# A change to a kernel

A Trainium2 kernel in raw Bass. Each change is traced through the code before it is run; then its result is given, and at the end why.

## The inputs

From the reference program:

~~~python
D_MODEL = 2048
BATCH = 1
SEQ = 512
DEPTH = 1
DEC_BATCH = 8
DEC_SEQ = 1
PAST_LEN = 256
PAGE_SIZE = 128
HEAD_DIM = 128
N_HEADS = D_MODEL // 256
N_KV = N_HEADS // 4
GQA_R = N_HEADS // N_KV
D_NSA = N_HEADS * HEAD_DIM
D_GM = D_MODEL // 2
SGU_GROUPS = D_GM // 128
SGU_GW = D_GM // SGU_GROUPS
CHUNK = 128
CMP_LEN = 32
CMP_STRIDE = 16
SEL_LEN = 64
N_SEL = 16
WINDOW = 512
N_BUCKETS = 32
MAX_DIST = 128
D_FF = 4 * D_MODEL
QBLOCK = 128
EPS = 1e-6
NEG = -1e30
FORCE = 1e6
N_IN = 2 * D_GM + D_NSA + 3 * 2 * N_KV * HEAD_DIM + 3 * N_HEADS + 2 * D_MODEL
kernel_name = 'hybrid_gmlp_nsa_decode_step'
_drawn_inputs = setup_inputs
def setup_inputs(seed: int = 0) -> dict:
    key = jax.random.key(seed)
    ks = jax.random.split(key, 32)
    n_pages = PAST_LEN // PAGE_SIZE
    n_pool = (5 * DEC_BATCH * n_pages) // 4
    win_buf = min(WINDOW, PAST_LEN)
    nrm = lambda k, shape, scale: jax.random.normal(k, shape, jnp.float32) * scale
    gain = lambda k, shape: 1.0 + 0.02 * jax.random.normal(k, shape, jnp.float32)
    page_table = jax.random.permutation(ks[0], n_pool)[:DEC_BATCH * n_pages]
    page_table = page_table.reshape(DEC_BATCH, n_pages).astype(jnp.int32)
    return {
        'x_prompt': nrm(ks[1], (BATCH, SEQ, D_MODEL), 1.0),
        'x_sample': nrm(ks[2], (DEC_BATCH, DEC_SEQ, D_MODEL), 1.0),
        'cache_cmp_kv': nrm(ks[3], (DEPTH, n_pool, PAGE_SIZE, 2, N_KV, HEAD_DIM), 1.0),
        'cache_sel_kv': nrm(ks[4], (DEPTH, n_pool, PAGE_SIZE, 2, N_KV, HEAD_DIM), 1.0),
        'state_win_kv': nrm(ks[5], (DEPTH, DEC_BATCH, win_buf, 2, N_KV, HEAD_DIM), 1.0),
        'page_table': page_table,
        'rel_bias': nrm(ks[6], (N_BUCKETS, N_HEADS), 0.5),
        'g_mix_norm': gain(ks[7], (DEPTH, D_MODEL)),
        'w_in': nrm(ks[8], (DEPTH, D_MODEL, N_IN), D_MODEL ** -0.5),
        'g_sgu': gain(ks[9], (DEPTH, D_GM)),
        'w_sgu': nrm(ks[10], (DEPTH, SGU_GROUPS, CHUNK, CHUNK), 0.5 * CHUNK ** -0.5),
        'b_sgu': 1.0 + nrm(ks[11], (DEPTH, SGU_GROUPS, CHUNK), 0.1),
        'g_q': gain(ks[12], (DEPTH, HEAD_DIM)),
        'g_k': gain(ks[13], (DEPTH, 3, HEAD_DIM)),
        'pos_cmp_k': nrm(ks[14], (DEPTH, CMP_LEN, HEAD_DIM), 0.1),
        'w_cmp_k': nrm(ks[15], (DEPTH, CMP_LEN, HEAD_DIM, HEAD_DIM), (CMP_LEN * HEAD_DIM) ** -0.5),
        'pos_cmp_v': nrm(ks[16], (DEPTH, CMP_LEN, HEAD_DIM), 0.1),
        'w_cmp_v': nrm(ks[17], (DEPTH, CMP_LEN, HEAD_DIM, HEAD_DIM), (CMP_LEN * HEAD_DIM) ** -0.5),
        'w_proj_gmlp': nrm(ks[18], (DEPTH, D_GM, D_MODEL), D_GM ** -0.5),
        'w_proj_nsa': nrm(ks[19], (DEPTH, D_NSA, D_MODEL), D_NSA ** -0.5),
        'w_out': nrm(ks[20], (DEPTH, D_MODEL, D_MODEL), D_MODEL ** -0.5),
        'g_mlp_norm': gain(ks[21], (DEPTH, D_MODEL)),
        'w_up': nrm(ks[22], (DEPTH, D_MODEL, D_FF), D_MODEL ** -0.5),
        'w_down': nrm(ks[23], (DEPTH, D_FF, D_MODEL), D_FF ** -0.5),
    }
def setup_inputs(seed=0):
    import zlib
    import numpy as np
    out = dict(_drawn_inputs(seed))
    spreads = {}
    factors = {'g_mix_norm': 2.73,
     'g_sgu': 2.832,
     'g_q': 8.0,
     'g_k': 8.0,
     'pos_cmp_k': 8.0,
     'g_mlp_norm': 3.158}
    for name, (base, spread) in spreads.items():
        noise = np.random.default_rng([zlib.crc32(name.encode()), seed]).standard_normal(out[name].shape)
        drawn = base * np.exp(spread * noise) if base else spread * noise
        out[name] = jnp.asarray(drawn.astype(out[name].dtype))
    for name, factor in factors.items():
        out[name] = (out[name] * factor).astype(out[name].dtype)
    return out
~~~

## The kernel

This version passes the check below. Parts that the changes do not touch are left out, as marked.

~~~python
from contextlib import ExitStack, contextmanager
import numpy as np
import concourse.bass as bass
from concourse import mybir
F32 = mybir.dt.float32
F32R = mybir.dt.float32r
I32 = mybir.dt.int32
ALU = mybir.AluOpType
ACT = mybir.ActivationFunctionType
P = 128
D_MODEL, SEQ, DEC, PAST, PAGE = 2048, 512, 8, 256, 128
HD, NH, NKV, REP = 128, 8, 2, 4
D_GM, GRP, D_FF = 1024, 8, 8192
CMP_LEN, STRIDE = 32, 16
N_POOL = 20
EPS = 1e-6
NEG = -1e30
NB = 32
TOK = SEQ + DEC
HT = TOK // 2
KT = D_MODEL // P
CH = 4
CK = KT // CH
CW = CK * P
MB = D_MODEL // P
NCH = SEQ // P
NPG = PAST // PAGE
U_CMP, U_KV, U_Q, U_VU, U_GATE = 0, 4, 12, 20, 36
# ... lines 29 to 34 left out
KP = KT // 2
# ... lines 36 to 58 left out
def whole(g, n):
    return type(g) is int and g == n
# ... lines 61 to 75 left out
        earlier = parts_of(g)[:parts_of(g).index(n)]
# ... lines 77 to 98 left out
    def previous(self, steps=1):
# ... lines 100 to 125 left out
W_USED = W_ALL
CJ = 8
W_PAIR = W_ALL // 2 + 1
NREL = 640
N_GATE = 3 * NH
X_SEL, X_WIN = 32, 64
# ... lines 132 to 137 stand in the diff
    def did(self, ins):
        ins.then_inc(self.sem, 1)
        self.local += 1
        self.n = self.n + 1
        self.eng.wait_ge(self.sem, self.n)
    @contextmanager
    def loop(self, first, last, per):
        with self.eng.Fori(first, last) as i:
            before, start = self.local, self.n
            self.n = start + (i - first) * per
            yield i
            assert self.local - before == per, (self.local - before, per)
        self.local = before + per * (last - first)
        self.n = start + per * (last - first)
def build(nc, t):
    with ExitStack() as ctx:
# ... lines 154 to 159 left out
        def at(name, shape, offset, dt=F32):
            assert offset % 32 == 0, name
            size = 4 * int(np.prod(shape[1:]))
            assert offset + size <= nc.sbuf_usable_end, (name, offset + size - nc.sbuf_usable_end)
            return nc.alloc_sbuf_tensor_at(name, shape, dt, offset=offset)
# ... lines 165 to 175 left out
        small = new("small", [P, 192])
        f1 = top[0]
        ident = new("ident", [P, P])
        z = new("z", [P, 2, TOK])
        na = new("na", [P, TOK])
# ... lines 181 to 184 left out
        a_hi = new("a_hi", [P, KT, TOK], F32R)
        a_lo = new("a_lo", [P, KT, TOK], F32R)
# ... lines 187 to 192 left out
        mx = small[:, 0:3]
        mn = small[:, 4:7]
        ls = small[:, 8:11]
        rl = small[:, 12:15]
        k_ss = small[:, 16:24]
        k_a = small[:, 24:32]
        k_r = small[:, 32:40]
        k_q = small[:, 40:48]
        k_rs = small[:, 48:56]
        minus_half = small[:, 56:64]
        w00 = small[:, 64:72]
# ... lines 204 to 209 stand in the diff
        k_t = new("k_t", [P, 4, TOK])
        v_row = new("v_row", [P, 4, NCH, HD])
        kc_t = new("kc_t", [P, NKV, W_USED])
        vc_t = new("vc_t", [P, NKV, W_USED])
        vc_p = new("vc_p", [P, NKV, HD])
        gates = new("gates", [P, NCH + 1, N_GATE])
# ... lines 216 to 220 left out
        u_t = at("u_t", [P, GRP, TOK], r1)
        v_t = at("v_t", [P, GRP, TOK], r1 + 4 * GRP * TOK)
        r1b = r1 + 8 * GRP * TOK
# ... lines 224 to 232 stand in the diff
        pages = new("pages", [P, 2, NPG, 512])
        r2_end = top[0]
        stage = at("stage", [P, 4, 512], r2 + 8192)
        vx_s = at("vx_s", [X_ROWS, NKV, HD], r2)
        pt_s = at("pt_s", [P, 64], r2 + 3072)
# ... lines 238 to 246 stand in the diff
        z_first = at("z_first", [P, 2, TOK], r3 + 4 * TOK)
        d_cmp = at("d_cmp", [P, 2, NKV, CJ // 2, W_PAIR - 1], r3 + 4 * TOK)
        s_cmp = [at("s_cmp", [P, CJ // 2, HD], r3 + 4 * TOK + 8 * NKV * (CJ // 2) * (W_PAIR - 1))[:, :, :],
                 q_t[:, NH - 1, 0:(CJ // 2) * HD].rearrange("p (j d) -> p j d", d=HD)]
# ... lines 251 to 256 left out
        vr_g = new("vr_g", [P, NCH, P])
        toep = new("toep", [P, SEQ])
        q_h = new("q_h", [P, SEQ])
# ... lines 260 to 297 left out
        mm = nc.alloc_psum_tensor("mm", [P, 4, 512], F32)
        aux = nc.alloc_psum_tensor("aux", [P, 4, 512], F32)
# ... lines 300 to 308 left out
        a_ready = sem("a_ready")
# ... lines 310 to 323 left out
        norm_base = sem("norm_base")
        last_squared, x2_added = sem("last_squared"), sem("x2_added")
        norm_guess = sem("norm_guess")
        z_made = mm_read
# ... lines 328 to 335 left out
        toep_loaded = sem("toep_loaded")
# ... lines 337 to 365 left out
        smp_out, smp_read = sem("smp_out"), sem("smp_read")
# ... lines 367 to 370 left out
        scored, s_max, s_exp, probs = sem("scored"), sem("s_max"), sem("s_exp"), sem("probs")
        p_turned, pt_sel_made, pt_made = sem("p_turned"), sem("pt_sel_made"), sem("pt_made")
        pads_set = sem("pads_set")
        u_mixed = sem("u_mixed")
        aux3_made, aux3_read = sem("aux3_made"), sem("aux3_read")
        g_tanh = sem("g_tanh")
        g_stored = [sem(f"g_stored{n}") for n in range(2)]
# ... lines 378 to 394 left out
        def carry(eng):
            if eng is nc.vector:
                eng.memset(small[:, 170:171], 0.0)
            else:
                eng.tensor_tensor(small[:, 171:172], ones[:, 0:1], ones[:, 0:1], ALU.mult)
        def num(u):
# ... lines 401 to 406 stand in the diff
            return w_raw[:, 2 * u[1] + c // 2, (c % 2) * CW:(c % 2 + 1) * CW]
        def pair(v):
            return mm[:, 2 * v:2 * v + 2, 0:HT]
# ... lines 410 to 443 left out
            return 2 * p.g + (p.q // 2 - 2)
        def x2_of(j, p):
            if type(j) is int and j == KP - 1:
# ... lines 447 to 452 stand in the diff
            return 5 + h + (1 if h >= NH // 2 else 0)
        block = ctx.enter_context(nc.Block())
        @block.sync
        def _(sp_):
# ... lines 457 to 475 left out
            def load(src, n):
                sp_.dma_start(w_raw[:, n, :], src).then_inc(ff_loaded[n], 16)
# ... lines 478 to 535 left out
        def _(pe):
            def unit(u, ah, al, ready, need, hooks=(), before=None, projections=False,
                     first_hook=None, among=None):
                n = num(u)
                if first_hook:
                    first_hook()
                for c in range(CH):
                    pe.wait_ge(lo_split, 4 * n + c + 1)
                    pe.wait_ge(ready, need(c))
                    if projections:
                        v = c // 2
                        if c % 2 == 0:
                            pe.wait_ge(mm_read, 2 * n - U_PROJ - 1 + v)
                    else:
                        v = u[1]
                        if c == 0 and type(n) is int and n < 4:
                            pe.wait_ge(first_read, n - 1)
                        elif c == 0:
                            pe.wait_ge(mm_read, before(u) if before else n - 1)
                    first = c % 2 == 0 if projections else c == 0
                    final = c % 2 == 1 if projections else c == CH - 1
                    for k in range(CK):
                        kt = CK * c + k
                        wh, wl = w_hi[:, c, k * P:(k + 1) * P], w_lo[:, c, k * P:(k + 1) * P]
                        for w, a, part in ((wh, ah, 0), (wh, al, 1), (wl, ah, 2)):
                            for h in range(2):
                                last = pe.matmul(mm[:, 2 * v + h, 0:HT], w, a[:, kt, h * HT:(h + 1) * HT],
                                                 start=first and k == 0 and part == 0,
                                                 stop=final and k == CK - 1 and part == 2)
                        if k == CK - 1:
                            last.then_inc(chunk_done, 1)
                        if among:
                            among(c, k)
                    if c < len(hooks) and hooks[c]:
                        hooks[c]()
# ... lines 571 to 733 left out
            def smp_turn_probs(b):
                def go():
                    pe.wait_ge(smp_probs, b + 1)
                    i8 = ident[0:NH, 0:NH]
                    for br in range(2):
                        for k in range(NPG):
                            dst, src = aux[:, 0, (2 * br + k) * NH:(2 * br + k + 1) * NH], sp[:, br, k * P:(k + 1) * P]
# ... lines 741 to 747 left out
            def smp_attend(n, first, last):
# ... lines 749 to 751 left out
                for i in range(first, last):
                    g, j = divmod(i, PER)
                    o, h = aux[:, 1, REP * g:REP * (g + 1)], slice(j * NH + REP * g, j * NH + REP * (g + 1))
                    if j < PER - 1:
                        ins = pe.matmul(o, stage[:, j, (NKV + g) * HD:(NKV + g + 1) * HD], pt_s[0:P, h],
                                        start=j == 0, stop=False)
                    else:
                        ins = pe.matmul(o, vx_s[:, g, :], pt_s[0:X_ROWS, h], start=False, stop=True)
                if last == NKV * PER:
                    ins.then_inc(smp_out, 1)
# ... lines 762 to 772 left out
                         lambda: (smp_values(0)(), smp_turn_keys(0)())])
            with pe.Fori(1, DEC - 1) as b:
                smp_pair(b, [None, smp_values(b), smp_turn_keys(b)], among=attend_among(b))
# ... lines 776 to 820 stand in the diff
                return go
# ... lines 822 to 840 stand in the diff
                         projections=True)
            late = lambda u: num(u) + MB - 1
            with pe.Fori(0, MB // 2) as i:
                for p in range(2):
                    unit((U_OUT // 2 + i, p), b_hi, b_lo, b_ready, x_need, before=late)
# ... lines 846 to 871 left out
            def up_part(p):
# ... lines 873 to 875 left out
                for b in range(2):
                    pe.wait_ge(ff_lo, p.e + b + 1)
                    if whole(p.g, 0):
                        pe.wait_ge(norm_base, N_NORM_X2 + 1)
# ... lines 880 to 965 left out
        def _(act):
# ... lines 967 to 975 left out
            def beside(u, jobs=(), first=None):
                if first:
                    first()
                for c in range(CH):
                    hi(after(u), c)
                    if c < len(jobs) and jobs[c]:
                        jobs[c]()
# ... lines 983 to 1035 left out
            def rows_out(n):
                act.wait_ge(z_made, n + 1)
                src = z_first[:, n, 0:SEQ] if n < 2 else z[:, n % 2, 0:SEQ]
# ... lines 1039 to 1049 left out
            def wg_hi():
                act.wait_ge(wg_loaded, 16)
                run(wg_parts[:, :, 0:N_GATE], wg_raw[:, :, :], ACT.Copy).then_inc(wg_hi_made, 1)
            def gates_tanh():
                act.wait_ge(gz_made, 1)
                run(gz[:, :, :], gz[:, :, :], ACT.Tanh, scale=0.5).then_inc(gz_tanh, 1)
# ... lines 1056 to 1060 left out
            for h in range(NH):
                n = U_Q + h
                jobs = [None, (lambda: guess(n_norm_q(h - 1))) if h else (lambda: (wg_hi(), v_rows(3))), None, None]
# ... lines 1064 to 1069 left out
            def smp_exps(b):
                act.wait_ge(smp_max, b + 1)
                for n, w in enumerate((PAST + 1, PAST + 1, W_SAMPLE)):
                    last = run(sp[:, n, 0:w], sp[:, n, 0:w], ACT.Exp, bias=mn[0:NH, n:n + 1],
                               accum_out=ls[0:NH, GATE_OF[n]:GATE_OF[n] + 1])
                last.then_inc(smp_exp, 1)
            def smp_ks_in(b):
                act.wait_ge(smp_kturned, 2 * b + 1)
                run(ks_t[:, :, 0:PAST], aux[:, 0, :].rearrange("p (g k) -> p g k", g=NKV), ACT.Copy,
                    scale=g_k[:, 1:2]).then_inc(smp_ks, 1)
            def gelu(b, p, dst):
# ... lines 1081 to 1090 stand in the diff
                beside((U_VU // 2 + b, 1), [lambda: smp_exps(b)])
                gelu(b, 1, u_t)
            beside((U_VU // 2, 0), [lambda: guess(n_norm_q(NH - 1)), None, None, lambda: smp_ks_in(0)])
            smp_pair(0)
            with act.Fori(1, DEC - 1) as b:
                beside((U_VU // 2 + b, 0), [None, None, lambda: smp_ks_in(b)])
                smp_pair(b)
            act.wait_ge(toep_stored, 16)
# ... lines 1099 to 1117 stand in the diff
                src = u_t[:, kt, :] if kt < GRP else q_t[:, kt - GRP, :]
                run(a_hi[:, kt, :], src, ACT.Copy).then_inc(act_hi, 1)
# ... lines 1120 to 1146 stand in the diff
                run(dst, src, func).then_inc(act_hi, 1)
            with act.Fori(0, MB // 2) as i:
                for p in range(2):
                    beside((U_PROJ // 2 + i, p))
                    split_hi(1 + 2 * i + p, b_hi[:, 2 * i + p, :], cm[:, :])
            def operands_hi(j):
# ... lines 1153 to 1156 left out
                run(at_t[:, j, 0:A_HALF], ops[:, :, :].rearrange("p a b -> p (a b)"), ACT.Copy).then_inc(at_hi, 1)
            def ff_hi_in(p, k, free=None):
# ... lines 1159 to 1163 left out
                run(hi_of(p, k), source(p, k), ACT.Copy).then_inc(ff_hi, 1)
# ... lines 1165 to 1173 left out
            act.wait_ge(mm_read, U_OUT + 2 * MB - 1)
            act.wait_ge(chunk_done, CH * UNITS)
# ... lines 1176 to 1181 left out
            act.wait_ge(mm_read, U_OUT + 2 * MB)
            run(nx[:, 1, :], x2_15[:, :], ACT.Square).then_inc(last_squared, 1)
            act.wait_ge(at_src, 5 * KP - 1)
            run(at_t[:, KP - 1, T2 * HT:A_HALF], ops_15[:, T2, :], ACT.Copy).then_inc(at_hi, 1)
# ... lines 1186 to 1212 left out
            def hidden_hi(g, r, n):
# ... lines 1214 to 1219 left out
                src = hid[r][:, :, :] if n == 0 else t_of(g, r)[:, :, :]
# ... lines 1221 to 1313 left out
        def _(dve):
# ... lines 1315 to 1320 left out
            def beside(u, jobs=(), first=None):
                if first:
                    first()
                for c in range(CH):
                    lo(after(u), c)
                    if c < len(jobs) and jobs[c]:
                        jobs[c]()
# ... lines 1328 to 1336 left out
            def scale_out(u, dst):
                dve.wait_ge(chunk_done, CH * num(u) + CH)
                dve.tensor_tensor(halves(dst), pair(u[1]), halves(rstd[:, :]), ALU.mult).then_inc(mm_read, 1)
# ... lines 1340 to 1557 left out
            def smp_result(n):
                dve.wait_ge(smp_out, n)
                carry(nc.vector)
                dve.tensor_copy(q_t[:, :, bass.ds(SEQ - 1 + n, 1)].rearrange("p h o -> p (h o)"), aux[:, 1, 0:NH]
                                ).then_inc(smp_read, 1)
# ... lines 1563 to 1583 left out
            def v_scaled(first, last):
                for g in range(first, last):
                    dve.scalar_tensor_tensor(v_t[:, g, :], v_t[:, g, :], g_sgu[:, g:g + 1], nr[:, :],
                                             ALU.mult, ALU.mult)
            def v_norm():
                newton(N_NORM_V, nr[:, :])
                dve.wait_ge(z_read, 2 * GRP)
                v_scaled(0, 1)
            def v_norm_end():
                v_scaled(GRP - 2, GRP - 1)
                dve.scalar_tensor_tensor(v_t[:, GRP - 1, :], v_t[:, GRP - 1, :], g_sgu[:, GRP - 1:GRP], nr[:, :],
                                         ALU.mult, ALU.mult).then_inc(v_normed, 1)
            def smp_gating():
                dve.wait_ge(v_normed, 1)
                dve.wait_ge(gm_loaded, 32)
                for g in range(GRP):
                    last = dve.tensor_scalar(na[:, DEC * g:DEC * (g + 1)], v_t[:, g, SEQ:TOK], w00[:, g:g + 1],
                                             b_bc[:, g, 0:1], ALU.mult, ALU.add)
# ... lines 1602 to 1680 stand in the diff
                    m = 2 * i + p
                    u = (U_PROJ // 2 + i, p)
                    n = num(u)
# ... lines 1684 to 1688 left out
                    dve.wait_ge(chunk_done, CH * n + CH)
                    dve.tensor_tensor(halves(cb[:, :]), pair(1), halves(g_in[:, p, 1, :]), ALU.mult).then_inc(mm_read, 1)
                    dve.wait_ge(mm_read, 2 * n - U_PROJ + 2)
                    dve.tensor_tensor(cm[:, :], ca[:, :], cb[:, :], ALU.add).then_inc(act_src, 1)
# ... lines 1693 to 1696 left out
            def scale(j, p, dst):
                dve.wait_ge(mm_read, U_OUT + MB + 2 * j + p + 1)
# ... lines 1699 to 1718 left out
            def x2_sum(i, p):
                u = (U_OUT // 2 + i, p)
                dve.wait_ge(x_in_loaded[p], 16 * i + 16)
                dve.wait_ge(chunk_done, CH * num(u) + CH)
                dve.tensor_tensor(halves(x2_of(i, p)), pair(p), halves(x2_of(i, p)), ALU.add).then_inc(mm_read, 1)
# ... lines 1724 to 1972 left out
        def _(pool):
# ... lines 1974 to 2020 left out
            def load_stage(b, kv, loaded):
                cut = slice(kv * NKV * HD, (kv + 1) * NKV * HD)
# ... lines 2023 to 2027 left out
            for n in range(2, 2 * CMP_LEN // CJ):
                pool.wait_ge(cmp_used, n - 1)
                load_w_cmp(n)
                if n == 2 * CMP_LEN // CJ - 2:
                    pool.wait_ge(gates_made, 1)
                    pool.dma_start(gate_d, gates[P - DEC:P, NCH, :]).then_inc(gate_stored, 16)
# ... lines 2034 to 2036 left out
            def smp_pair(b, ahead):
# ... lines 2038 to 2047 left out
                pool.tensor_tensor(acc_v[:, :], acc_v[:, :], sq[:, :], ALU.add).then_inc(v_acc, 1)
            pool.wait_ge(cmp_used, 2 * CMP_LEN // CJ)
# ... lines 2050 to 2056 left out
            pool.wait_ge(smp_read, DEC)
            pool.memset(pt_cmp[:, :], 0.0).then_inc(pads_set, 1)
# ... lines 2059 to 2062 left out
            pool.affine_select(out=wm[:, :, :], in_=wm[:, :, :], compare_op=ALU.is_ge, fill=0.0, base=0,
                               pattern=[[0, GRP], [1, P]], channel_multiplier=-1).then_inc(w_masked, 1)
            pool.wait_ge(v_normed, 1)
            pool.dma_start(t["v_t"], v_t[:, :, SEQ - P:TOK]).then_inc(v_stored, 16)
            with steps.loop(0, MB, 2) as m:
                for p in range(2):
                    pool.wait_ge(g_tanh, 2 * m + p + 1)
# ... lines 2070 to 2076 stand in the diff
            with pool.Fori(0, MB // 2) as i:
                for p in range(2):
                    pool.wait_ge(mm_read, U_PROJ + 2 * (2 * i + p) - 2)
                    pool.dma_start(g_in[:, p, :, :], merge_d.rearrange("(m t) p n -> m p t n", t=2)[2 * i + p]
                                   ).then_inc(g_loaded[p], 16)
            pool.wait_ge(mm_read, U_OUT + MB)
            pool.wait_ge(b_ready, MB)
# ... lines 2084 to 2086 left out
            def x2_spill(i, p):
                m = 2 * i + p
                pool.wait_ge(mm_read, U_OUT + MB + m + 1)
# ... lines 2090 to 2100 left out
                pool.tensor_tensor(acc_x[:, :], acc_x[:, :], x_sq[:, :], ALU.add).then_inc(x2_squared, 1)
# ... lines 2102 to 2112 left out
            for p in range(2):
                pool.wait_ge(x2_stored[p], 16 * (MB // 2))
# ... lines 2115 to 2167 left out
    def blocks(w, rows=KT):
# ... lines 2169 to 2226 left out
    order = {"cmp": [0, 1, 2, 3], "sel": [4, 6, 5, 7], "win": [8, 10, 9, 11]}
# ... lines 2228 to 2235 left out
~~~

## The check

Each version is built for the chip and then run in the instruction-level simulator with its race detector on. The run must end, and the outputs must be finite and agree with the reference within bounds. A version can fail by a data race, a semaphore race, a deadlock, NaN or inf, wrong values, a read of memory that it has not written, or a refusal by the build. The simulator fills memory that was never written with NaN and refuses most reads of bytes that still belong to an earlier tile.

## Change 1, to the kernel above

~~~diff
--- before.py
+++ after.py
@@ -132,6 +132,15 @@
 X_ROWS = X_WIN + 1
 def seen(i):
     return (P * (i + 1) - CMP_LEN) // STRIDE + 1
+BLOCKS = ((0, 3), (1, 2))
+SEL, WIN, CMP = range(3)
+IN_BANK = ((((False, SEL),), ((False, WIN),), ((True, SEL), (True, WIN), (False, CMP), (True, CMP))),
+           (((False, CMP), (False, SEL)), ((True, CMP), (False, WIN)), ((True, SEL), (True, WIN))))
+def score_place(w, small, branch):
+    short = P * (BLOCKS[w][0] + 1)
+    if branch == CMP:
+        return (2, 384 if small else 256) if w == 0 else (1 if small else 0, 384)
+    return (2, short * branch) if small else (branch, 0)
 class Steps:
     def __init__(self, eng, sem):
         self.eng, self.sem, self.n, self.local = eng, sem, 0, 0
@@ -204,6 +213,10 @@
         v_new = small[:, 80:112].rearrange("p (s b) -> p s b", s=4)
         gs_row = small[0:NH, 112:136].rearrange("p (b j) -> p b j", b=DEC)
         vs_tmp = small[:, 136:144]
+        mx_p = small[:, 176:182]
+        mn_p = small[:, 182:188]
+        ls_p = small[:, 0:6]
+        rl_p = small[:, 8:14]
         qm = small[:, 144:160].rearrange("p (g h) -> p g h", g=NKV)
         zone = top[0]
         q_t = new("q_t", [P, NH, TOK])
@@ -224,9 +237,9 @@
         ks_t = at("ks_t", [P, NKV, PAST + 4], r1b)
         kw_t = at("kw_t", [P, NKV, PAST + 4], r1b + 2080)
         sp = at("sp", [NH, 3, PAST + 4], r1b + 4160)
-        p_s = at("p_s", [P, SEQ], r1b)
-        p_w = at("p_w", [P, SEQ], r1b + 2048)
-        p_c = at("p_c", [P, 32], r1b + 4096)
+        p_long = at("p_long", [P, 2, SEQ], r1b)
+        p_short = at("p_short", [P, 2, SEQ // 2], r1b + 4096)
+        p_c = at("p_c", [P, NCH, 32], r1b + 6144)
         assert r1b + 8192 <= r1_end
         r2 = top[0]
         w_cmp = new("w_cmp", [P, 2, CJ, HD])
@@ -238,9 +251,10 @@
         junk = at("junk", [P, 8, HD], r2 + 4096)
         wm = at("wm", [P, GRP, P], r2)
         b_bc = at("b_bc", [P, GRP, P], r2 + 4096)
-        pt_sel = at("pt_sel", [P, NCH, P], r2 + 8192)
-        pt_win = at("pt_win", [P, NCH, P], r2 + 10240)
-        pt_cmp = at("pt_cmp", [P, P], r2 + 12288)
+        pt_long = at("pt_long", [P, 2, NCH, P], r2 + 8192)
+        pt_short = at("pt_short", [P, 2, 2, P], r2 + 12288)
+        pt_cmp = at("pt_cmp", [P, 2, P], r2 + 14336)
+        assert r2 + 15360 <= r2_end
         r3 = top[0]
         sq = new("sq", [P, TOK])
         acc_v = new("acc_v", [P, TOK])
@@ -401,6 +415,16 @@
             return 2 * u[0] + u[1]
         def after(u):
             return (u[0], 1) if u[1] == 0 else (u[0] + 1, 0)
+        def score_tile(w, small, branch, width, rows=P):
+            n, o = score_place(w, small, branch)
+            return aux[0:rows, n, o:o + width]
+        def probs_of(w, small, branch):
+            i = BLOCKS[w][0 if small else 1]
+            if branch == CMP:
+                return p_c[:, i, 0:seen(i)]
+            return (p_short if small else p_long)[:, branch, 0:P * (i + 1)]
+        def turned_of(small, branch):
+            return (pt_short if small else pt_long)[:, branch, :, :]
         def straight(n):
             return (n // 2, n % 2)
         def raw(u, c):
@@ -447,6 +471,10 @@
                 return (x2_14, x2_15)[p][:, :]
             return x_home[:, j, p * TOK:(p + 1) * TOK]
         GATE_OF = (1, 2, 0)
+        def softmax_order(w):
+            return [(n, small, br) for n in range(3) for small, br in IN_BANK[w][n]]
+        def sum_of(small, branch):
+            return (0 if small else 3) + GATE_OF[branch]
         CONSTS = 16 * 3
         N_NORM_K, N_NORM_C, N_NORM_V, N_NORM_X2 = 1, 9, 14, 15
         def n_norm_q(h):
@@ -776,45 +804,59 @@
             smp_pair(DEC - 1, [None, smp_values(DEC - 1), smp_turn_keys(DEC - 1)],
                      lambda: (norm_sum(N_NORM_V, acc_v, (v_acc, GRP), 2), smp_attend(DEC, 0, NKV * PER)),
                      attend_among(DEC - 1))
-            def scores(g, h, i):
+            def scores(g, h, w):
                 def go():
-                    a = NCH * h + i
+                    a = 2 * h + w
                     pe.wait_ge(q_copied, h + 1)
-                    pe.wait_ge(pt_sel_made, a)
-                    pe.wait_ge(pt_made, a)
-                    qi = q_h[:, P * i:P * (i + 1)]
-                    pe.matmul(aux[:, 0, 0:P * (i + 1)], qi, k_t[:, g, 0:P * (i + 1)], start=True, stop=True)
-                    pe.wait_ge(smp_read, DEC)
-                    pe.matmul(aux[:, 1, 0:P * (i + 1)], qi, k_t[:, 2 + g, 0:P * (i + 1)], start=True, stop=True)
-                    pe.wait_ge(norm_base, N_NORM_V + 1)
-                    pe.matmul(aux[:, 2, 0:seen(i)], qi, kc_t[:, g, 0:seen(i)], start=True, stop=True
-                              ).then_inc(scored, 1)
+                    if not whole(a, 0):
+                        pe.wait_ge(pt_sel_made, a)
+                        pe.wait_ge(pt_made, a)
+                    for n in range(3):
+                        if n == 1:
+                            pe.wait_ge(smp_read, DEC)
+                        if n == 2:
+                            pe.wait_ge(norm_base, N_NORM_V + 1)
+                        for small, br in IN_BANK[w][n]:
+                            i = BLOCKS[w][0 if small else 1]
+                            keys = kc_t[:, g, 0:seen(i)] if br == CMP else k_t[:, 2 * br + g, 0:P * (i + 1)]
+                            last = pe.matmul(score_tile(w, small, br, seen(i) if br == CMP else P * (i + 1)),
+                                             q_h[:, P * i:P * (i + 1)], keys, start=True, stop=True)
+                        last.then_inc(scored, 1)
                 return go
-            def turn_probs(g, h, i):
+            def turn_probs(g, h, w):
                 def go():
-                    pe.wait_ge(probs, NCH * h + i + 1)
-                    for n, src in enumerate((p_s, p_w)):
-                        for k in range(i + 1):
-                            pe.transpose(aux[:, n, k * P:(k + 1) * P], src[:, k * P:(k + 1) * P], ident[:, :])
-                    pe.transpose(aux[0:32, 2, 0:P], p_c[:, 0:32], ident[:, :]).then_inc(p_turned, 1)
+                    pe.wait_ge(probs, 2 * h + w + 1)
+                    for n in range(3):
+                        for small, br in IN_BANK[w][n]:
+                            i = BLOCKS[w][0 if small else 1]
+                            if br == CMP:
+                                last = pe.transpose(score_tile(w, small, CMP, P, 32), p_c[:, i, :], ident[:, :])
+                                continue
+                            src, o = probs_of(w, small, br), score_place(w, small, br)[1]
+                            for k in range(i + 1):
+                                last = pe.transpose(aux[:, n, o + k * P:o + (k + 1) * P], src[:, k * P:(k + 1) * P],
+                                                    ident[:, :])
+                        last.then_inc(p_turned, 1)
                 return go
-            def attend(g, h, i):
+            def attend(g, h, w):
                 def go():
-                    pe.wait_ge(pt_sel_made, NCH * h + i + 1)
-                    pe.wait_ge(pt_made, NCH * h + i + 1)
-                    pe.wait_ge(aux3_read, 6 * h + (0, 1, 3, 5)[i])
-                    o = aux[:, 3, 0:P]
-                    for k in range(i + 1):
-                        pe.matmul(o, v_row[:, g, k, :], pt_sel[:, k, :], start=k == 0, stop=False)
-                    for k in range(i + 1):
-                        pe.matmul(o, v_row[:, 2 + g, k, :], pt_win[:, k, :], start=False, stop=False)
-                    pe.matmul(o, vc_p[:, g, :], pt_cmp[:, :], start=False, stop=True
-                              ).then_inc(aux3_made, 1)
+                    pe.wait_ge(pt_sel_made, 2 * h + w + 1)
+                    pe.wait_ge(pt_made, 2 * h + w + 1)
+                    if not whole(h, 0) or w > 0:
+                        pe.wait_ge(aux3_read, 4 * h + 2 * w)
+                    for n, small in ((1, False), (0, True)):
+                        i, o = BLOCKS[w][n], aux[:, 3, n * P:(n + 1) * P]
+                        for br in (SEL, WIN):
+                            for k in range(i + 1):
+                                pe.matmul(o, v_row[:, 2 * br + g, k, :], turned_of(small, br)[:, k, :],
+                                          start=br == SEL and k == 0, stop=False)
+                        last = pe.matmul(o, vc_p[:, g, :], pt_cmp[:, 1 if small else 0, :], start=False, stop=True)
+                    last.then_inc(aux3_made, 1)
                 return go
             def turn_group(h):
                 def go():
                     pe.wait_ge(v_copied, h + 1)
-                    pe.wait_ge(aux3_read, 6 * h + 2)
+                    pe.wait_ge(aux3_read, 4 * h + 1)
                     for k in range(NCH):
                         last = pe.transpose(aux[:, 3, k * P:(k + 1) * P], v_g[:, k * P:(k + 1) * P], ident[:, :])
                     last.then_inc(aux3_made, 1)
@@ -822,19 +864,28 @@
             def mix_group(h):
                 def go():
                     pe.wait_ge(w_masked, 1)
-                    pe.wait_ge(aux3_read, 6 * h + 4)
+                    pe.wait_ge(aux3_read, 4 * h + 3)
                     for k in range(NCH):
                         last = pe.matmul(aux[:, 3, k * P:(k + 1) * P], vr_g[:, k, :], wm[:, h, :],
                                          start=True, stop=True)
                     last.then_inc(aux3_made, 1)
                 return go
-            for g in range(NKV):
-                with pe.Fori(REP * g, REP * (g + 1)) as h:
-                    for i in range(NCH):
-                        u = (U_GATE // 2 + 2 * h + i // 2, i % 2)
-                        unit(u, a_hi, a_lo, a_ready, x_need,
-                             [None, (None, None, turn_group(h), mix_group(h))[i],
-                              turn_probs(g, h, i), attend(g, h, i)], first_hook=scores(g, h, i))
+            def gate_unit(m, p, hooks=(), first_hook=None):
+                unit((U_GATE // 2 + m, p), a_hi, a_lo, a_ready, x_need, hooks, first_hook=first_hook)
+            def head(g, h):
+                for w in range(2):
+                    other = turn_group(h) if w else None if whole(h, 0) else mix_group(h - 1)
+                    gate_unit(h, w, [None, other, turn_probs(g, h, w), attend(g, h, w)], scores(g, h, w))
+            head(0, 0)
+            with pe.Fori(1, REP) as h:
+                head(0, h)
+            with pe.Fori(REP, NH) as h:
+                head(1, h)
+            gate_unit(NH, 0, [None, mix_group(NH - 1)])
+            gate_unit(NH, 1)
+            with pe.Fori(NH + 1, MB) as m:
+                for p in range(2):
+                    gate_unit(m, p)
             with pe.Fori(0, MB // 2) as i:
                 for p in range(2):
                     unit((U_PROJ // 2 + i, p), a_hi, a_lo, a_ready, lambda c: KT + CK * (c + 1),
@@ -1081,10 +1132,12 @@
                 act.wait_ge(z_made, U_VU + 2 * b + p + 1)
                 run(dst[:, b, :], z[:, p, :], ACT.Gelu_apprx_tanh).then_inc(z_read, 1)
             def load_bias(h):
-                act.wait_ge(s_max, NCH * h)
+                if not whole(h, 0):
+                    act.wait_ge(s_max, 6 * h)
                 act.dma_start(toep[:, :], toep_d[h]).then_inc(toep_loaded, 16)
             def copy_queries(h):
-                act.wait_ge(scored, NCH * h)
+                if not whole(h, 0):
+                    act.wait_ge(scored, 6 * h)
                 run(q_h[:, :], q_t[:, h, 0:SEQ], ACT.Copy).then_inc(q_copied, 1)
             def smp_pair(b):
                 gelu(b, 0, v_t)
@@ -1099,19 +1152,28 @@
             load_bias(0)
             beside((U_VU // 2 + DEC - 1, 0), [None, lambda: copy_queries(0), lambda: smp_ks_in(DEC - 1)])
             smp_pair(DEC - 1)
-            def exps(a, i):
-                act.wait_ge(s_max, a + 1)
-                for n, (x, w) in enumerate(((p_s, P * (i + 1)), (p_w, P * (i + 1)), (p_c, seen(i)))):
-                    last = run(x[:, 0:w], x[:, 0:w], ACT.Exp, bias=mn[:, n:n + 1],
-                               accum_out=ls[:, GATE_OF[n]:GATE_OF[n] + 1])
+            def exps(a, w):
+                for k, (n, small, br) in enumerate(softmax_order(w)):
+                    act.wait_ge(s_max, 3 * a + n + 1)
+                    x, j = probs_of(w, small, br), sum_of(small, br)
+                    last = run(x, x, ACT.Exp, bias=mn_p[:, k:k + 1], accum_out=ls_p[:, j:j + 1])
                 last.then_inc(s_exp, 1)
-            def probs_out(a, i):
-                act.wait_ge(p_turned, a + 1)
-                run(pt_sel[:, 0:i + 1, :], aux[:, 0, 0:P * (i + 1)].rearrange("p (k q) -> p k q", k=i + 1),
-                    ACT.Copy).then_inc(pt_sel_made, 1)
+            def probs_out(a, w):
+                i0, i1 = BLOCKS[w]
+                act.wait_ge(p_turned, 3 * a + 1)
+                run(pt_long[:, SEL, 0:i1 + 1, :], score_tile(w, False, SEL, P * (i1 + 1)).rearrange(
+                    "p (k q) -> p k q", k=i1 + 1), ACT.Copy)
+                if w == 1:
+                    run(pt_cmp[0:32, 0, :], score_tile(w, False, CMP, P, 32), ACT.Copy)
+                act.wait_ge(p_turned, 3 * a + 3)
+                if w == 0:
+                    run(pt_cmp[0:32, :, :], aux[0:32, 2, 256:512].rearrange("p (b q) -> p b q", b=2), ACT.Copy)
+                run(pt_short[:, :, 0:i0 + 1, :], aux[:, 2, 0:2 * P * (i0 + 1)].rearrange(
+                    "p (n k q) -> p n k q", n=2, k=i0 + 1), ACT.Copy).then_inc(pt_sel_made, 1)
             def copy_values(h):
                 act.wait_ge(v_normed, 1)
-                act.wait_ge(aux3_read, 6 * h)
+                if not whole(h, 0):
+                    act.wait_ge(aux3_read, 4 * h - 2)
                 run(v_g[:, :], v_t[:, h, :], ACT.Copy).then_inc(v_copied, 1)
             def mixed(kt):
                 act.wait_ge(chunk_done, CH * (U_PROJ - 1) + kt // CK + 1)
@@ -1120,27 +1182,31 @@
             def mixed_tiles(first, end):
                 for kt in range(first, end):
                     mixed(kt)
+            def gate_out(m, p):
+                act.wait_ge(z_made, U_GATE + 2 * m + p + 1)
+                run(z[:, p, :], z[:, p, :], ACT.Tanh, scale=0.5).then_inc(g_tanh, 1)
             def head(h, ahead, extra=None):
-                for i in range(NCH):
-                    a = NCH * h + i
-                    u = (U_GATE // 2 + 2 * h + i // 2, i % 2)
-                    jobs = [extra if i == 0 else None, None, lambda: probs_out(a, i), None]
-                    if i == 2:
-                        jobs[0] = lambda: copy_values(h)
-                    if i == NCH - 1 and ahead:
-                        jobs[:2] = [lambda: load_bias(h + 1), lambda: copy_queries(h + 1)]
-                    if i == NCH - 1 and not ahead:
-                        jobs = [lambda: mixed_tiles(0, CK), None, jobs[2], lambda: (act.wait_ge(u_mixed, NH), mixed_tiles(CK, GRP))]
-                    beside(u, jobs, first=lambda: exps(a, i))
-                    act.wait_ge(z_made, num(u) + 1)
-                    run(z[:, i % 2, :], z[:, i % 2, :], ACT.Tanh, scale=0.5).then_inc(g_tanh, 1)
+                for w in range(2):
+                    a = 2 * h + w
+                    jobs = [extra if w == 0 else (lambda: copy_values(h)), None, lambda: probs_out(a, w), None]
+                    if w == 1 and ahead:
+                        jobs[1] = lambda: (load_bias(h + 1), copy_queries(h + 1))
+                    beside((U_GATE // 2 + h, w), jobs, first=lambda: exps(a, w))
+                    gate_out(h, w)
             head(0, True, lambda: guess(N_NORM_V))
-            with act.Fori(1, REP) as h:
-                head(h, True)
-            with act.Fori(REP, NH - 1) as h:
+            with act.Fori(1, NH - 1) as h:
                 head(h, True)
             head(NH - 1, False)
-            act.wait_ge(aux3_read, 6 * NH)
+            with act.Fori(NH, MB - 1) as m:
+                for p in range(2):
+                    beside((U_GATE // 2 + m, p))
+                    gate_out(m, p)
+            beside((U_GATE // 2 + MB - 1, 0))
+            gate_out(MB - 1, 0)
+            act.wait_ge(u_mixed, NH)
+            act.wait_ge(aux3_read, 4 * NH)
+            beside((U_GATE // 2 + MB - 1, 1), [lambda: mixed_tiles(0, CK), None, None, lambda: mixed_tiles(CK, GRP)])
+            gate_out(MB - 1, 1)
             mixed_tiles(GRP, KT)
             def split_hi(count, dst, src, func=ACT.Copy):
                 act.wait_ge(act_src, count)
@@ -1602,79 +1668,101 @@
                 steps.did(last)
                 steps.did(dve.tensor_tensor(u_t[:, :, SEQ:TOK], u_t[:, :, SEQ:TOK],
                                             na[:, 0:DEC * GRP].rearrange("p (g b) -> p g b", g=GRP), ALU.mult))
-            def softmax(h, a, i):
-                dve.wait_ge(scored, a + 1)
-                if i == 0:
-                    dve.wait_ge(toep_loaded, 16 * h + 16)
-                dve.memset(p_c[:, seen(i):32], 0.0)
-                o = SEQ - P * (i + 1)
-                w = P * (i + 1)
-                oc = o + CMP_LEN - 1
-                for n, (x, s_, bias) in enumerate((
-                        (p_s[:, 0:w], aux[:, 0, 0:w], toep[:, o:SEQ]),
-                        (p_w[:, 0:w], aux[:, 1, 0:w], toep[:, o:SEQ]),
-                        (p_c[:, 0:seen(i)], aux[:, 2, 0:seen(i)], toep[:, oc:oc + STRIDE * (seen(i) - 1) + 1:STRIDE]))):
-                    last = dve.tensor_tensor_reduce(x, s_, bias, 1.0, -3e38, ALU.add, ALU.max, mx[:, n:n + 1])
-                steps.did(last)
-                dve.tensor_scalar(mn, mx, -1.0, -0.1 * NEG, ALU.mult, ALU.min).then_inc(s_max, 1)
-            def divide(h, a, i):
+            def softmax(h, a, w):
+                order = softmax_order(w)
+                for k, (n, small, br) in enumerate(order):
+                    if k == 0 or order[k - 1][0] != n:
+                        dve.wait_ge(scored, 3 * a + n + 1)
+                        if k == 0 and w == 0:
+                            dve.wait_ge(toep_loaded, 16 * h + 16)
+                        carry(nc.vector)
+                        first = k
+                    i = BLOCKS[w][0 if small else 1]
+                    x, o = probs_of(w, small, br), SEQ - P * (i + 1)
+                    cut = slice(o, SEQ) if br != CMP else slice(o + CMP_LEN - 1,
+                                                                o + CMP_LEN - 1 + STRIDE * (seen(i) - 1) + 1, STRIDE)
+                    width = seen(i) if br == CMP else P * (i + 1)
+                    last = dve.tensor_tensor_reduce(x, score_tile(w, small, br, width), toep[:, cut], 1.0, -3e38,
+                                                    ALU.add, ALU.max, mx_p[:, k:k + 1])
+                    if k + 1 == len(order) or order[k + 1][0] != n:
+                        steps.did(last)
+                        dve.tensor_scalar(mn_p[:, first:k + 1], mx_p[:, first:k + 1], -1.0, -0.1 * NEG, ALU.mult, ALU.min
+                                          ).then_inc(s_max, 1)
+            def divide(h, a, w):
                 dve.wait_ge(s_exp, a + 1)
-                steps.did(dve.tensor_scalar(ls, ls, 1e-30, None, ALU.max))
-                steps.did(dve.reciprocal(rl, ls))
-                steps.did(dve.tensor_tensor(rl, rl, gates[:, i, bass.ds(3 * h, 3)], ALU.mult))
-                for n, (x, w) in enumerate(((p_s, P * (i + 1)), (p_w, P * (i + 1)), (p_c, seen(i)))):
-                    last = dve.tensor_scalar(x[:, 0:w], x[:, 0:w], rl[:, GATE_OF[n]:GATE_OF[n] + 1], None, ALU.mult)
+                steps.did(dve.tensor_scalar(ls_p, ls_p, 1e-30, None, ALU.max))
+                steps.did(dve.reciprocal(rl_p, ls_p))
+                b0, b1 = BLOCKS[w]
+                r = rl_p.rearrange("p (b j) -> p b j", b=2)
+                steps.did(dve.tensor_tensor(r, r, gates[:, b0:b1 + 1:b1 - b0, bass.ds(3 * h, 3)], ALU.mult))
+                for _, small, br in softmax_order(w):
+                    x, k = probs_of(w, small, br), sum_of(small, br)
+                    last = dve.tensor_scalar(x, x, rl_p[:, k:k + 1], None, ALU.mult)
                 last.then_inc(probs, 1)
-            def group(h, i):
-                if i == 2:
-                    dve.wait_ge(aux3_made, 6 * h + 3)
-                    dve.tensor_copy(vr_g[:, :, :], aux[:, 3, :].rearrange("p (k c) -> p k c", k=NCH)
-                                    ).then_inc(aux3_read, 1)
-                if i == 3:
-                    dve.wait_ge(aux3_made, 6 * h + 5)
-                    dve.tensor_tensor(na[:, 0:SEQ].rearrange("p (k t) -> p k t", k=NCH),
-                                      aux[:, 3, :].rearrange("p (k t) -> p k t", k=NCH),
-                                      b_bc[:, bass.ds(h, 1), :].to_broadcast([P, NCH, P]), ALU.add
-                                      ).then_inc(aux3_read, 1)
-                    dve.wait_ge(aux3_read, 6 * h + 5)
-                    dve.tensor_tensor(u_t[:, h, 0:SEQ], u_t[:, h, 0:SEQ], na[:, 0:SEQ], ALU.mult).then_inc(u_mixed, 1)
-            def probs_out(a, i):
-                dve.wait_ge(p_turned, a + 1)
-                dve.tensor_copy(pt_win[:, 0:i + 1, :], aux[:, 1, 0:P * (i + 1)].rearrange("p (k q) -> p k q", k=i + 1))
-                dve.tensor_copy(pt_cmp[0:32, :], aux[0:32, 2, 0:P]).then_inc(pt_made, 1)
+            def group_in(h):
+                dve.wait_ge(aux3_made, 4 * h + 2)
+                dve.tensor_copy(vr_g[:, :, :], aux[:, 3, :].rearrange("p (k c) -> p k c", k=NCH)
+                                ).then_inc(aux3_read, 1)
+            def group_mixed(h):
+                dve.wait_ge(aux3_made, 4 * h + 4)
+                dve.tensor_tensor(na[:, 0:SEQ].rearrange("p (k t) -> p k t", k=NCH),
+                                  aux[:, 3, :].rearrange("p (k t) -> p k t", k=NCH),
+                                  b_bc[:, bass.ds(h, 1), :].to_broadcast([P, NCH, P]), ALU.add
+                                  ).then_inc(aux3_read, 1)
+                dve.wait_ge(aux3_read, 4 * h + 4)
+                dve.tensor_tensor(u_t[:, h, 0:SEQ], u_t[:, h, 0:SEQ], na[:, 0:SEQ], ALU.mult).then_inc(u_mixed, 1)
+            def probs_out(a, w):
+                i1 = BLOCKS[w][1]
+                dve.wait_ge(p_turned, 3 * a + 2)
+                if w == 1:
+                    dve.tensor_copy(pt_cmp[0:32, 1, :], score_tile(w, True, CMP, P, 32))
+                dve.tensor_copy(pt_long[:, WIN, 0:i1 + 1, :], score_tile(w, False, WIN, P * (i1 + 1)).rearrange(
+                    "p (k q) -> p k q", k=i1 + 1)).then_inc(pt_made, 1)
             def mixed(first, end):
                 for kt in range(first, end):
                     src = u_t[:, kt, :] if kt < GRP else q_t[:, kt - GRP, :]
                     dve.wait_ge(act_hi, KT + kt + 1)
                     dve.tensor_tensor(a_lo[:, kt, :], src, a_hi[:, kt, :].bitcast(F32), ALU.subtract
                                       ).then_inc(a_ready, 1)
+            def gate_out(m, p):
+                if not whole(m, 0):
+                    dve.wait_ge(g_stored[p], 16 * m)
+                scale_out((U_GATE // 2 + m, p), z[:, p, :])
             def head(h, extra=()):
-                for i in range(NCH):
-                    a = NCH * h + i
-                    u = (U_GATE // 2 + 2 * h + i // 2, i % 2)
-                    more_jobs = extra[i] if i < len(extra) else [None] * CH
-                    jobs = [[lambda: divide(h, a, i)], [lambda: group(h, i)] if i >= 2 else [],
-                            [lambda: probs_out(a, i)], []]
+                for w in range(2):
+                    a = 2 * h + w
+                    more_jobs = extra[w] if extra else [None] * CH
+                    other = [lambda: group_in(h)] if w else [] if whole(h, 0) else [lambda: group_mixed(h - 1)]
+                    jobs = [[lambda: divide(h, a, w)], other, [lambda: probs_out(a, w)], []]
                     for c in range(CH):
                         if more_jobs[c]:
                             jobs[c].append(more_jobs[c])
                     together = lambda fs: (lambda: [f() for f in fs])
-                    beside(u, [together(fs) for fs in jobs], first=lambda: softmax(h, a, i))
-                    dve.wait_ge(g_stored[i % 2], 32 * h + 16 * (i // 2))
-                    scale_out(u, z[:, i % 2, :])
-                    dve.wait_ge(aux3_made, 6 * h + (1, 2, 4, 6)[i])
-                    dve.tensor_copy(q_t[:, h, P * i:P * (i + 1)], aux[:, 3, 0:P]).then_inc(aux3_read, 1)
+                    beside((U_GATE // 2 + h, w), [together(fs) for fs in jobs], first=lambda: softmax(h, a, w))
+                    gate_out(h, w)
+                    dve.wait_ge(aux3_made, 4 * h + 1 + 2 * w)
+                    b0, b1 = BLOCKS[w]
+                    dve.tensor_copy(q_t[:, h, 0:SEQ].rearrange("p (k q) -> p k q", k=NCH)[:, b0:b1 + 1:b1 - b0, :],
+                                    aux[:, 3, 0:2 * P].rearrange("p (k q) -> p k q", k=2)).then_inc(aux3_read, 1)
             dve.wait_ge(gates_made, 1)
             dve.wait_ge(pads_set, 1)
-            head(0, [[None, None, v_norm, lambda: v_scaled(1, 2)],
-                     [lambda: v_scaled(2, 3), lambda: v_scaled(3, 5), lambda: v_scaled(5, 6), v_norm_end],
+            steps.did(dve.memset(p_c[:, :, :], 0.0))
+            head(0, [[None, v_norm, lambda: v_scaled(1, 4), lambda: (v_scaled(4, GRP - 2), v_norm_end())],
                      [None, None, None, smp_gating]])
-            with steps.loop(1, REP, 16) as h:
+            with steps.loop(1, NH, 12) as h:
                 head(h)
-            with steps.loop(REP, NH - 1, 16) as h:
-                head(h)
-            head(NH - 1, [[None] * CH] * 3 + [[lambda: mixed(0, CK), None, None, lambda: (dve.wait_ge(u_mixed, NH), mixed(CK, GRP))]])
-            dve.wait_ge(aux3_read, 6 * NH)
+            beside((U_GATE // 2 + NH, 0), [None, lambda: group_mixed(NH - 1)])
+            gate_out(NH, 0)
+            beside((U_GATE // 2 + NH, 1))
+            gate_out(NH, 1)
+            with dve.Fori(NH + 1, MB - 1) as m:
+                for p in range(2):
+                    beside((U_GATE // 2 + m, p))
+                    gate_out(m, p)
+            beside((U_GATE // 2 + MB - 1, 0))
+            gate_out(MB - 1, 0)
+            beside((U_GATE // 2 + MB - 1, 1), [lambda: mixed(0, CK), None, None, lambda: mixed(CK, GRP)])
+            gate_out(MB - 1, 1)
             mixed(GRP, KT)
             with dve.Fori(0, MB // 2) as i:
                 for p in range(2):
@@ -2070,7 +2158,7 @@
                     carry(nc.gpsimd)
                     steps.did(pool.tensor_scalar(z[:, p, :], z[:, p, :], 0.5, 0.5, ALU.mult, ALU.add))
                     pool.dma_start(merge_d[2 * m + p], z[:, p, :]).then_inc(g_stored[p], 16)
-            pool.wait_ge(aux3_read, 6 * NH)
+            pool.wait_ge(aux3_read, 4 * NH)
             pool.wait_ge(v_stored, 16)
             for p in range(2):
                 pool.wait_ge(g_stored[p], 16 * MB)
~~~

### Trace

1. The hunks in order.
- Constants: `BLOCKS`, `IN_BANK` and `score_place` place scores for two query blocks at once in aux banks 0-2.
- `small`: adds `mx_p` 176:182, `mn_p` 182:188, `ls_p` 0:6, `rl_p` 8:14.
- r1b region: `p_long`, `p_short` and `p_c` replace `p_s`, `p_w` and the old `p_c`.
- r2 region: `pt_long`, `pt_short`, and a 3-D `pt_cmp`.
- Helper functions: `score_tile`, `probs_of`, `turned_of`, `softmax_order`, `sum_of`.
- PE: two windows per head; `scored` and `p_turned` rise by 3 per window; `aux3_made` by 4 per head; mix moves to the next head; gate units 8..15 run without heads.
- ACT: `exps`, `probs_out`, `copy_values`, bias and query loads, `gate_out`, tail.
- DVE: `softmax`, `divide`, groups, `p_c` memset, tail.
- Pool: final wait becomes `4 * NH`.

2. Bank layout. Here `seen` of 0..3 is 7, 15, 23, 31. For w=0 (blocks 0 and 3): bank 0 has large SEL 0:512 and bank 1 large WIN 0:512. Bank 2 has small SEL 0:128, small WIN 128:256, large CMP from 256 and small CMP from 384. For w=1 (blocks 1 and 2): bank 0 has large SEL 0:384 and large CMP from 384; bank 1 has large WIN 0:384 and small CMP from 384; bank 2 has SEL 0:256 and WIN 256:512. Transposed CMP takes 128 columns and still ends at 512. Nothing overlaps or crosses a bank.

3. Do several `start=True` groups per bank destroy each other? The Trainium skill's PSUM page says the first-matmul flag clears written bits over the bank, not data. Every score matmul is start and stop in one, so nothing later accumulates. In `attend`, the large group at 128:256 runs to its `stop=True` before the small group's start. No open group is cut.

4. SBUF space. `p_long` is 4096 bytes, `p_short` 2048, `p_c` 512: the end is r1b+6656, under the asserted 8192. `pt_long` spans r2+8192..12288, `pt_short` ..14336, `pt_cmp` ..15360. `w_cmp` and `pages` give r2 16384 bytes, so the assertion holds. Offsets are multiples of 32.

5. Old owners of those bytes. `sp` spans r1b+4160..7280 and now lies under `p_short` and `p_c`. DVE does `dve.wait_ge(pads_set, 1)` before `steps.did(dve.memset(p_c...))`. Pool gives `pads_set` after `pool.wait_ge(smp_read, DEC)`, which follows the last sample attend, and PE turned `sp` before that. `ks_t` and `kw_t` are finished by the same chain. `stage`, under the `pt_*` buffers, is last read by that attend too.

6. `pool.memset(pt_cmp[:, :], 0.0)` stays while `pt_cmp` is now [P, 2, P]. Two indices on three dimensions are taken as leading indices, as `toep_d[h]` does with one, so both planes are zeroed. ACT and DVE then write only rows 0:32, after `probs`, which DVE gives after its pads wait. Rows 32:128 stay zero for the `vc_p` matmul.

7. `small` overlaps. `ls_p` covers the sample `mx` and part of `mn`; `rl_p` covers `ls` and part of `rl`. ACT first writes `ls_p` after `s_max` 1, which DVE gives after sample work; ACT's own `mn` reads are earlier. Users of columns 176:188 in left-out lines cannot be seen.

8. `softmax` for a=0: waits `scored` 1, 2, 3; the groups hold k=0, k=1 and k=2..5. Each group ends with `steps.did(last)` before `mn_p` reads `mx_p`. For w=1 the groups are k=0,1; 2,3; 4,5. `exps` waits `3 * a + n + 1`, and `s_exp` comes on the sixth Exp. The next window's `mn_p` write follows DVE's `s_exp` wait, so ACT is finished with the bias.

9. `steps` count. Three from `softmax` and three from `divide` per window make 6, so 12 per head, equal to `steps.loop(1, NH, 12)`. The loop's assertion holds.

10. `divide` order. `rl_p` as (b j): b=0 is small. `gates[:, b0:b1 + 1:b1 - b0, ...]` picks 0 and 3, then 1 and 2, small first. `sum_of` uses 0 for small and 3 for large plus `GATE_OF`. These agree.

11. `p_c` padding: each block has its own row, so a zero tail beyond `seen(i)` survives, and the 32-column transpose reads no unwritten byte. The bias cuts: block 0 is 415:512:16, 7 values; block 3 is 31:512:16, 31 values.

12. Turned probabilities. ACT waits `3 * a + 1` for bank 0 and `3 * a + 3` for bank 2; DVE waits `3 * a + 2` for bank 1. PE moves on to another bank each time, so could ACT or DVE meet PE in one bank? The increment sits on the last transpose of the bank, and the next `scores` waits `pt_sel_made` and `pt_made` at `a`. Closed. For w=0, columns 256:512 give large then small, matching `pt_cmp` index 0 and 1; for w=1 ACT writes index 0 and DVE index 1.

13. Bank 3 counts. Head 0 made: attend 1, turn 2, attend 3. Head 1: mix(0) 4, attend 5, turn 6, attend 7. Head 7 ends at 31, and mix(7) in unit (8, 0) is 32. Reads follow in the same order: `group_in(h)` waits 4h+2, `group_mixed(h - 1)` waits 4h, the copy waits 4h+1+2w. PE waits 4h before attend w=0, 4h+1 before turn, 4h+2 before attend w=1, and 4h+3 before mix. All match; the final 32 equals `4 * NH` in ACT and Pool.

14. Output placement: `attend` puts small at 0:128 and large at 128:256; the copy sends k=0 to block b0 and k=1 to b1. Queries for head h were already copied into `q_h`.

15. Reuse across heads. `copy_values(h)` waits `4 * h - 2`, the read after turn h-1, so `v_g` is free. `vr_g` is rewritten after DVE took mix h-1. `load_bias(h + 1)` waits `s_max` 6h+6 and `copy_queries(h + 1)` waits `scored` 6h+6, both the last of head h.

16. Deadlock in head 0? ACT runs `exps(0, 0)` before `guess(N_NORM_V)`, and `s_max` 3 needs `scored` 3, which needs `norm_base`. The incrementer of `norm_base` is left out. Before the change ACT's first `s_max` wait required that same `norm_base` value ahead of the same guess, so the dependency is not new. `v_norm` moves to c=1, after ACT's job at c=0. `v_normed` comes at w=0, c=3; `copy_values(0)` waits for it at w=1. Scaling covers 0, 1..3, 4..5, 6 and 7.

17. Tail. `mixed_tiles(0, CK)` follows `u_mixed` NH and `aux3_read` 32, both reachable from unit (8, 0), and each tile waits its chunk of unit 67. DVE lost its own `u_mixed` wait, but its `act_hi` wait comes after ACT's. Gate units are 16 pairs on PE, ACT and DVE, and `g_stored[p]` at 16m matches Pool.

18. Weighing. No fault is found. The riskiest new access is the `p_c` memset over `sp`, closed by `dve.wait_ge(pads_set, 1)`. The remaining doubt is in left-out users of `small` 176:188 and of the renumbered semaphores. The forecast is a pass.

Verdict before the run: it passes the check (chance of passing: 83 in 100).

### Result

The version passed the check. It also gave the right result on a Trainium2 chip.

## Why change 1 passed

A near version failed with a data race:

~~~text
PsumBankConflict: PSUM bank conflict (core 0): DVE READ(aux) and the earlier Activation READ(aux) both use PSUM bank 6, partitions 0-31, and nothing orders them: the earlier instruction is Activation instruction #323 and engine DVE is only synchronized with Activation instructions through #321.
Prior Instruction I-9634 : ACT Activation wait:S[p_turned]>=3 out=[dt.float32@pt_short_90_set:[[512, 128], [1, 128]]] in=[dt.float32@aux_set+1024:[[2048, 128], [1, 128]], 0, 1, 0] func=ActivationFunctionType.Copy  update:S[pt_sel_made]++1
[cut]
~~~

From that version to this one (the hunks that bear on the fault; 6 others are left out):

~~~diff
--- before.py
+++ after.py
@@ -1159,17 +1154,21 @@
             smp_pair(DEC - 1)
             def exps(a, w):
-                for n, (small, br) in enumerate(SOFTMAX_ORDER):
-                    if n < 3:
-                        act.wait_ge(s_max, 3 * a + n + 1)
-                    x = probs_of(w, small, br)
-                    last = run(x, x, ACT.Exp, bias=mn_p[:, n:n + 1], accum_out=ls_p[:, sum_of(small, br):sum_of(small, br) + 1])
+                for k, (n, small, br) in enumerate(softmax_order(w)):
+                    act.wait_ge(s_max, 3 * a + n + 1)
+                    x, j = probs_of(w, small, br), sum_of(small, br)
+                    last = run(x, x, ACT.Exp, bias=mn_p[:, k:k + 1], accum_out=ls_p[:, j:j + 1])
                 last.then_inc(s_exp, 1)
             def probs_out(a, w):
-                for small, count in ((False, 1), (True, 3)):
-                    i = BLOCKS[w][0 if small else 1]
-                    act.wait_ge(p_turned, 3 * a + count)
-                    last = run(turned_of(small, SEL)[:, 0:i + 1, :], score_tile(w, small, SEL, P * (i + 1)).rearrange(
-                        "p (k q) -> p k q", k=i + 1), ACT.Copy)
-                last.then_inc(pt_sel_made, 1)
+                i0, i1 = BLOCKS[w]
+                act.wait_ge(p_turned, 3 * a + 1)
+                run(pt_long[:, SEL, 0:i1 + 1, :], score_tile(w, False, SEL, P * (i1 + 1)).rearrange(
+                    "p (k q) -> p k q", k=i1 + 1), ACT.Copy)
+                if w == 1:
+                    run(pt_cmp[0:32, 0, :], score_tile(w, False, CMP, P, 32), ACT.Copy)
+                act.wait_ge(p_turned, 3 * a + 3)
+                if w == 0:
+                    run(pt_cmp[0:32, :, :], aux[0:32, 2, 256:512].rearrange("p (b q) -> p b q", b=2), ACT.Copy)
+                run(pt_short[:, :, 0:i0 + 1, :], aux[:, 2, 0:2 * P * (i0 + 1)].rearrange(
+                    "p (n k q) -> p n k q", n=2, k=i0 + 1), ACT.Copy).then_inc(pt_sel_made, 1)
             def copy_values(h):
                 act.wait_ge(v_normed, 1)
@@ -1714,11 +1713,10 @@
                 dve.tensor_tensor(u_t[:, h, 0:SEQ], u_t[:, h, 0:SEQ], na[:, 0:SEQ], ALU.mult).then_inc(u_mixed, 1)
             def probs_out(a, w):
-                for small, count in ((False, 2), (True, 3)):
-                    i = BLOCKS[w][0 if small else 1]
-                    dve.wait_ge(p_turned, 3 * a + count)
-                    dve.tensor_copy(turned_of(small, WIN)[:, 0:i + 1, :], score_tile(w, small, WIN, P * (i + 1)).rearrange(
-                        "p (k q) -> p k q", k=i + 1))
-                src = aux[0:32, 0:2, 384:512] if w else aux[0:32, 2, 256:512].rearrange("p (b q) -> p b q", b=2)
-                dve.tensor_copy(pt_cmp[0:32, :, :], src).then_inc(pt_made, 1)
+                i1 = BLOCKS[w][1]
+                dve.wait_ge(p_turned, 3 * a + 2)
+                if w == 1:
+                    dve.tensor_copy(pt_cmp[0:32, 1, :], score_tile(w, True, CMP, P, 32))
+                dve.tensor_copy(pt_long[:, WIN, 0:i1 + 1, :], score_tile(w, False, WIN, P * (i1 + 1)).rearrange(
+                    "p (k q) -> p k q", k=i1 + 1)).then_inc(pt_made, 1)
             def mixed(first, end):
                 for kt in range(first, end):
~~~

The easiest break is ACT and DVE reading the same `aux` bank while both move turned probabilities out. PE's `p_turned` releases both engines, but nothing orders one engine's read against the other's.

In the near version ACT copied the small SEL tile after `p_turned` reached 3. DVE, after the same count, copied the small WIN tile and, for w=0, `aux[0:32, 2, 256:512]`. All of these lie in `aux` bank 2. The message names PSUM bank 6, which is `aux` bank 2 if `mm` holds banks 0 to 3. It shows ACT's copy into `pt_short`, reading `aux_set+1024`, as the unordered earlier access. The DVE instruction is cut, so the message as printed does not show which of these DVE copies it was; both read the same bank.

This version gives each bank one reader. ACT takes bank 0 and all of bank 2, including `pt_short[:, :, 0:i0 + 1, :]` for SEL and WIN together. DVE waits `3 * a + 2` and reads only bank 1. At w=1 the CMP tiles split with their banks: large with ACT, small with DVE. The next `scores` waits on `pt_sel_made` and `pt_made` before PE writes again.

The rule comes from the message and from the Trainium skill's PSUM page, which counts two reads of one bank and quadrant as a collision.

The trace in hindsight. Step 12 decided it: it puts ACT on banks 0 and 2 and DVE on bank 1. It asks only whether "ACT or DVE meet PE in one bank", so the ACT against DVE pair, the one that failed in the near version, is closed by the assignment without being named. Step 18 ranks the `p_c` memset as riskiest instead.

Step 6 guessed that two indices on a three-dimensional `pt_cmp` zero both planes. Steps 7 and 16 leaned on left-out lines: other users of `small` 176:188 and the incrementer of `norm_base`. The pass settles these for the runs made: the build accepted the indexing, no unwritten read or race was reported, and nothing deadlocked. The chip run gave the right result as well.

To carry over. When several score tiles are packed into one PSUM bank and copied out by both ACT and DVE, list the readers of each bank and quadrant: a shared PE semaphore does not order the two engines, so each bank and quadrant needs one reader or a wait between them.
